# A change to a kernel

A Trainium2 kernel in raw Bass. Each change is traced through the code before it is run; then its result is given, and at the end why.

## The inputs

From the reference program:

~~~python
D_MODEL = 1024
BATCH = 1
SEQ = 256
DEPTH = 1
ATT_Q_HEADS = 8
ATT_KV_HEADS = 2
ATT_HEAD_DIM = 64
WINDOW = 128
ATT_BLOCK = 128
GLA_HEADS = 4
GLA_DK = 64
GLA_DV = 128
GLA_GATE_RANK = 16
GLA_GATE_NORMALIZER = 16.0
GLA_CHUNK = 64
N_EXPERTS = 32
TOP_K = 4
D_EXPERT = 1024
SWIGLU_LIMIT = 7.0
SWIGLU_ALPHA = 1.702
MOE_BLOCK = 128
NORM_EPS = 1e-6
ATT_WIDTH = ATT_Q_HEADS * ATT_HEAD_DIM
ATT_KV_WIDTH = ATT_KV_HEADS * ATT_HEAD_DIM
GLA_K_WIDTH = GLA_HEADS * GLA_DK
GLA_V_WIDTH = GLA_HEADS * GLA_DV
MIX_WIDTH = ATT_WIDTH + GLA_V_WIDTH
IN_SPLITS = (ATT_WIDTH, ATT_KV_WIDTH, ATT_KV_WIDTH, GLA_K_WIDTH, GLA_K_WIDTH, GLA_V_WIDTH, GLA_V_WIDTH, GLA_GATE_RANK)
IN_WIDTH = 2 * ATT_WIDTH + 2 * ATT_KV_WIDTH + 2 * GLA_K_WIDTH + 2 * GLA_V_WIDTH + GLA_GATE_RANK - ATT_WIDTH
D_FF = 2816
A_HEADS = 8
A_HEAD_DIM = 64
A_WIDTH = A_HEADS * A_HEAD_DIM
MOBA_BLOCK = 256
MOBA_TOPK = 3
Q_CHUNK = 64
G_GROUPS = 8
G_CHUNK = 128
G_WIDTH = 512
G_GROUP_DIM = G_WIDTH // G_GROUPS
def setup_inputs(seed=0):
    out = dict(first_inputs(seed))
    for name, value in second_inputs(seed + 1).items():
        if name != "x":
            out[name + "_2"] = value
    return out
def setup_inputs(seed=0):
    import zlib
    import numpy as np
    out = dict(_drawn_inputs(seed))
    spreads = {}
    factors = {'g_post_mix': 4.626,
     'g_post_ffn': 8.0,
     'g_gla_norm': 2.715,
     'sinks': 4.359,
     'b_router': 3.606,
     'b_mlp1': 7.807,
     'b_mlp2': 8.0,
     'ffn1_norm_2': 2.792,
     'mix_norm_2': 2.812,
     'gmlp_ln_g_2': 8.0,
     'gmlp_ln_b_2': 45.82,
     'gmlp_b_s_2': 3.798,
     'b_gate_2': 8.0,
     'ffn2_norm_2': 3.149}
    for name, (base, spread) in spreads.items():
        noise = np.random.default_rng([zlib.crc32(name.encode()), seed]).standard_normal(out[name].shape)
        drawn = base * np.exp(spread * noise) if base else spread * noise
        out[name] = __import__('jax').numpy.asarray(drawn.astype(out[name].dtype))
    for name, factor in factors.items():
        out[name] = (out[name] * factor).astype(out[name].dtype)
    return out
~~~

## The kernel

This version passes the check below. Parts that the changes do not touch are left out, as marked.

~~~python
from contextlib import ExitStack
import concourse.bass as bass
from concourse import mybir
ACT = mybir.ActivationFunctionType
ALU = mybir.AluOpType
F32 = mybir.dt.float32
F32R = mybir.dt.float32r
BF16 = mybir.dt.bfloat16
I32 = mybir.dt.int32
AX = mybir.AxisListType.X
D = 1024
NE = 32
EPS = 1e-6
SLOT = 8192
NEAR = 7
NSLOT = 19
# ... lines 17 to 23 left out
class Queue:
    def __init__(self, sem):
        self.sem = sem
        self.items = []
        self.seen = {}
    def wait(self, after):
        for t in after:
            if isinstance(t, list):
                self.wait(t)
            elif t is not None and self.seen.get(t[0], 0) < t[1]:
                self.seen[t[0]] = t[1]
                self.items.append(("wait", t[0].h, t[1]))
    def __call__(self, fn, *after, sig=True, sem=None, by=1):
        self.wait(after)
        s = sem or self.sem
        if sig:
            s.n += by
            self.items.append(("sig", fn, s.h, by))
        else:
            self.items.append(("op", fn))
        return (s, s.n)
    def now(self):
        return (self.sem, self.sem.n)
def play(nc, eng, name, items):
    root = nc.cur_bb
    def run(items):
        for it in items:
            if it[0] == "wait":
                eng.wait_ge(it[1], it[2])
            elif it[0] == "op":
# ... lines 54 to 67 stand in the diff
                count = eng.value_load(ap)
                eng.br_cond(count > bound, f"{name}_more{tag}", f"{name}_less{tag}")
                nc.switch_bb(f"{name}_more{tag}", parent=root)
                run(body)
                eng.br(f"{name}_done{tag}")
                nc.switch_bb(f"{name}_less{tag}", parent=root)
                eng.sem_inc(sem, n)
# ... lines 75 to 85 stand in the diff
    run(items)
def seldom(queues, far_sems, ap, bound, tag, body, inline=True):
    held = [(q.items, dict(q.seen)) for q in queues]
    n0 = [s.n for s in far_sems]
    for q in queues:
        q.items = []
    body()
# ... lines 93 to 116 stand in the diff
    cols: bass.AP,
    rowbc: bass.AP,
    b_ada: bass.AP,
    g_post: bass.AP,
    w_up: bass.AP,
    w_router: bass.AP,
    b1: bass.AP,
    w_ada: bass.AP,
    w_in: bass.AP,
# ... lines 126 to 143 left out
):
    ctx = ExitStack()
    with ctx:
        sem = lambda name: Sem(ctx.enter_context(nc.semaphore(name)))
        bank = [ctx.enter_context(nc.psum_tensor(f"bank{i}", [128, 512], F32)) for i in range(8)]
        pe, act, dve, pool, sp = (Queue(sem(n)) for n in ("pe", "act", "dve", "pool", "sp"))
        rel = sem("rel")
        far_sems = [sem(n) for n in ("far_pe", "far_act", "far_dve")]
        base = (nc.sbuf_base + 31) // 32 * 32
        end = nc.sbuf_usable_end // 32 * 32
        place = {}
        class Arena:
            def __init__(self, lo, hi):
                self.lo, self.at, self.hi = lo, lo, hi
            def __call__(self, name, shape, dt=F32):
# ... lines 159 to 161 left out
                t = nc.alloc_sbuf_tensor_at(name, shape, dt, offset=self.at)
                place[name] = (self.at, self.at + n)
                self.at += (n + 31) // 32 * 32
                assert self.at <= self.hi, (name, self.at - self.hi)
                return t
        keep = Arena(base, end)
        h = keep("h", [128, 2, D])
        ident = keep("ident", [128, 128])
# ... lines 170 to 172 left out
        zsel = keep("zsel", [128, 64])
# ... lines 174 to 180 left out
        near = keep.at
        z0 = near + NEAR * SLOT
        slots = [
            nc.alloc_sbuf_tensor_at(f"slot{i}", [128, 2048], F32, offset=near + i * SLOT) for i in range(NSLOT)
        ]
        moe0 = near + NSLOT * SLOT
        slot_sem = [sem(f"slot{i}") for i in range(NSLOT)]
        chunks = []
        slot_gate = [[] for _ in range(NSLOT)]
        def chunk(src, slot, width=2048):
            chunks.append({"src": src, "slot": slot, "w": width, "done": None})
            return len(chunks) - 1
        extras = {}
        def landed(i):
            s = chunks[i]["slot"]
            return (slot_sem[s], 16 * sum(c["slot"] == s for c in chunks[: i + 1]))
        def buf(i):
            return slots[chunks[i]["slot"]]
        turn = [0]
        def stream(src, n, width=2048, held=None, slots_=None):
            if slots_ is not None:
                return [chunk(src(j), s, width) for j, s in enumerate(slots_)]
# ... lines 203 to 224 left out
        far = lambda *i: [NEAR + j for j in i]
# ... lines 226 to 230 left out
        c_w1, c_w2 = [], []
# ... lines 232 to 245 left out
        def mm(o, l, r, start, stop, *after, **kw):
            kw.setdefault("sig", False)
            return pe(lambda e: e.matmul(o, l, r, start=start, stop=stop), *after, **kw)
# ... lines 249 to 251 left out
        def af(o, i, func, *after, **kw):
            return act(lambda e: e.activation(o, i, func, **kw), *after)
        def tt(q, o, a, b, op, *after):
            return q(lambda e: e.tensor_tensor(o, a, b, op), *after)
        def ts(q, o, a, s1, op0, *after, s2=None, op1=None):
            if op1 is None:
                return q(lambda e: e.tensor_scalar(o, a, s1, None, op0=op0), *after)
            return q(lambda e: e.tensor_scalar(o, a, s1, s2, op0=op0, op1=op1), *after)
        def stt(o, a, s, b, op0, op1, *after):
            return dve(lambda e: e.scalar_tensor_tensor(o, a, s, b, op0, op1), *after)
        def cp(q, o, i, *after):
            return q(lambda e: e.tensor_copy(o, i), *after)
        def fill(q, o, v, *after):
            return q(lambda e: e.memset(o, v), *after)
        def load(q, s, dst, src, *after):
            return q(lambda e: e.dma_start(dst, src), *after, sem=s, by=16)
        free = [[] for _ in range(8)]
# ... lines 269 to 288 left out
        rare = Arena(z0 + 8 * SLOT, moe0)
# ... lines 290 to 294 left out
        rare = Arena(z0 + 9 * SLOT, moe0)
# ... lines 296 to 314 left out
        brow = later("brow", [128, 1536], F32R)
        rare = Arena(z0 + 10 * SLOT, moe0)
# ... lines 317 to 327 left out
        s_x, s_cols, s_rows, s_ada, s_post, s_up, s_rt, s_b1 = (
            sem(n) for n in ("s_x", "s_cols", "s_rows", "s_ada", "s_post", "s_up", "s_rt", "s_b1")
# ... lines 330 to 374 left out
        t_iota = pool(
# ... lines 376 to 379 left out
        t_zs = tt(pool, zsel[:, :], ident[:, 0:64], ident[:, 64:128], ALU.add, t_id)
# ... lines 381 to 386 left out
        pieces = []
# ... lines 388 to 399 left out
        def split_to(k):
            while split_at[0] <= min(k, len(pieces) - 1):
# ... lines 402 to 406 left out
                waits = [landed(p["chunk"])] + list(piece_gate)
                if n >= NPIECE:
                    assert pieces[n - NPIECE]["used"]
                    waits.append(pieces[n - NPIECE]["used"])
                if p["g"]:
                    for j, g in enumerate(p["g"]):
                        c = slice(j * w // 2, (j + 1) * w // 2)
                        th = af(hi[:, c], src[:, c], ACT.Copy, *waits, scale=g)
                        tl = stt(lo[:, c], src[:, c], g, hi[:, c].bitcast(F32), ALU.mult, ALU.subtract, th, *waits)
                else:
                    th = af(hi[:, 0:w], src, ACT.Copy, *waits)
# ... lines 418 to 431 left out
        T = {}
# ... lines 433 to 476 left out
        def evac(q, o, b, t, *after, src=None):
            i = src(bank[b]) if src else bank[b][:, 0 : o.shape[-1]]
            if q is act:
                r = af(o, i, ACT.Copy, t, *after)
            else:
                r = cp(q, o, i, t, *after)
            free[b] = [r]
            return r
# ... lines 485 to 497 left out
        p_out = add_pieces(c_out)
        mod_products(0, 0, range(6))
        x_t(0)
        t_xt = x_t(1)
# ... lines 502 to 506 left out
        free[0] = [t_mod]
# ... lines 508 to 512 left out
        free[1] = [t_a1]
# ... lines 514 to 565 left out
        x_of = lambda k, b: x_ready[k]
# ... lines 567 to 690 left out
        def maxima(tb, banks, s, toks, mask, sink, st, *after):
            n = 128 * (tb + 1)
            per = 512 // n
            mx, nm, es, _ = (st[:, 8 * i : 8 * i + 8] for i in range(4))
# ... lines 695 to 708 left out
        def exponents(s, t_nm, sink, st):
            _, nm, es, den = (st[:, 8 * i : 8 * i + 8] for i in range(4))
# ... lines 711 to 716 left out
        def normalised(s, t, sink, st):
            mx, _, es, den = (st[:, 8 * i : 8 * i + 8] for i in range(4))
# ... lines 719 to 878 left out
        def shift_logits():
            w = scp[:, 0, :]
            t = dve(lambda e: e.tensor_reduce(w, wsh[:, :, :].rearrange("p k e -> p e k"), axis=AX, op=ALU.add), T["wsh"],
                    T["mod2"])
            t = mm(bank[7][:, 0:NE], ones[:, :], w, True, True, t, t_ones, *free[7], sig=True)
            T["brs"] = tt(dve, brs[:, :], bank[7][:, 0:NE], brt, ALU.add, t, t_rows)
            free[7] = [T["brs"]]
        def rows(first, nk, xh, xl, ready, b_of, hooks=None, lead=None, before_last=None, alone=2):
            toks = [None, None]
            for turn_ in turns(nk, lead, before_last, alone):
                if turn_ is lead:
                    lead()
                    continue
                if turn_ is before_last:
# ... lines 893 to 899 left out
                st = [m[:, b * 128 : b * 128 + 128] for m in (xh(k), xl(k))]
                for x_, w_ in ((0, hi), (0, lo), (1, hi)):
                    for g in range(2):
                        bk = b_of[b][g]
                        t = mm(bank[bk][:, :], st[x_], w_[:, 512 * g : 512 * g + 512],
                               k == 0 and x_ == 0 and w_ is hi, k == nk - 1 and x_ == 1, got, ready(k, b),
                               *(free[bk] if k == 0 else ()), sig=x_ == 1 and g == 1 and (b == 1 or k == nk - 1))
                toks[b] = t
                if b:
                    pieces[first + k]["used"] = t
            return toks
        def residual(b, t, y_of, gg, t_gg, col, tmp, sqr):
            at_ = lambda i: stat[:, col + 4 * b + i : col + 4 * b + i + 1]
            half = lambda g: slice(512 * g, 512 * g + 512)
            def square(g, *after):
                return af(sqr[:, half(g)], bank[y_of[b][g]][:, :], ACT.Square, *after, accum_out=at_(g))
# ... lines 916 to 918 left out
            if t[0] is t[1]:
# ... lines 920 to 927 left out
            t1 = tt(dve, at_(2), at_(0), at_(1), ALU.add, t1)
            t_r = rsqrt_mean(col + 4 * b + 2, 1, D, t1)
            return lambda: [
                stt(h[:, b, c], tmp[:, b, c], at_(3), h[:, b, c], ALU.mult, ALU.add, t_r, t2)
# ... lines 932 to 935 left out
        sqr = over("sqr", "XH", "XH", [128, D])
        rest = []
        t = rows(p_out, 8, mixh, mixl, lambda k, b: T["ov"] if k > 3 else [T["v1"], T["v0"]], y_of,
# ... lines 939 to 943 left out
        for i, gate_ in enumerate((
            [T["pv"]], [T["pt1"]], [T["ov"], T["o"]], [T["pv"], T["o"]], [pieces[p_out + 3]["used"]], [t_og], [T["o"], T["r"]],
# ... lines 946 to 948 left out
        t_sh2, t_a2 = T["sh2"], T["a2"]
        moe = Arena(place["brow"][1], end)
        xt = moe("xt", [128, 8, 128])
        ypair = moe("ypair", [128, D])
        h2t = nc.alloc_sbuf_tensor_at("h2t", [128, 8, 256], F32, offset=place["xt"][0])
        oh, ow = (moe(n, [128, 2, 128]) for n in ("oh", "ow"))
        ws = [moe(f"ws{i}", [128, 2, 128]) for i in range(2)]
        selt = [[moe(f"selt{i}{j}", [128, 128], F32R) for j in range(2)] for i in range(2)]
        sq2 = nc.alloc_sbuf_tensor_at("sq2", [128, D], F32, offset=place["oh"][0])
        u_g, u_s, u_l = (moe(n, [128, 512]) for n in ("u_g", "u_s", "u_l"))
        at = moe("at", [128, 4, 128])
        lg, rp, sel, gate, pos = (moe(n, [128, 2, NE]) for n in ("lg", "rp", "sel", "gate", "pos"))
        top8 = moe("top8", [128, 2, 8])
        cnt = moe("cnt", [1, NE], I32)
        over_u = Arena(*place["u_g"])
        oh_x = over_u("oh_x", [128, 2, 32])
        ow_x = over_u("ow_x", [128, 2, 2, 32])
        ohz = nc.alloc_sbuf_tensor_at("ohz", [128, 512], BF16, offset=place["u_s"][0])
# ... lines 967 to 973 stand in the diff
        t_tr, t_ns = [], []
        nscale = [stat[:, 26 + 2 * b : 27 + 2 * b] for b in range(2)]
        def columns_of(b):
            square = lambda: af(sq2[:, :], h[:, b, :], ACT.Square, t_h[b], act.now(), accum_out=stat[:, 25 + 2 * b : 26 + 2 * b])
            if b:
                t_sq = square()
            for g in range(2):
                bk = ((2, 3), (6, 7))[b][g]
                for j in range(4):
                    k = 4 * g + j
                    t = tr(bank[bk][:, 128 * j : 128 * j + 128], h[:, b, k * 128 : k * 128 + 128], t_h[b][g], *free[bk],
                           sig=j == 3)
                t_tr.append(evac((dve, act)[g], h2t[:, 4 * g : 4 * g + 4, b * 128 : b * 128 + 128], bk, t, src=three))
            if b == 0:
                t_sq = square()
            t_ns.append(rsqrt_mean(25 + 2 * b, 1, D, t_sq))
# ... lines 990 to 994 left out
        def chosen(b, bk, t):
            t = t_lg = stt(lg[:, b, :], bank[bk][:, 0:NE], nscale[b], brs[:, :], ALU.mult, ALU.add, t, t_ns[b], T["brs"])
            free[bk] = [t]
            t = dve(lambda e: e.max(top8[:, b, :], lg[:, b, :]), t)
            t = fill(dve, top8[:, b, 4:8], FAR, t)
            t = dve(lambda e: e.match_replace(rp[:, b, :], top8[:, b, :], lg[:, b, :], -FAR), t)
            return tt(dve, sel[:, b, :], rp[:, b, :], lg[:, b, :], ALU.not_equal, t)
        t_selt = [None] * 2
        def selections(p):
            i = p % 2
# ... lines 1005 to 1012 stand in the diff
            return ts(q, o[:, b, 64 * s_ : 64 * s_ + 64], iota[:, 0:64], pos[:, b, e : e + 1], ALU.is_equal, t_pos[b],
                      t_iota, t_ns[b], s2=nscale[b], op1=ALU.mult)
        def placed(b, bk, t):
            t_pos[b] = stt(pos[:, b, :], bank[bk][:, 0:NE], 1.0, sel[:, b, :], ALU.add, ALU.mult, t)
            free[bk] = [t_pos[b]]
            return [one_hot(dve, oh, 0, s_, b) for s_ in range(2)]
        acc = ((4, 5), (6, 7))
        t_pos = [None, None]
        columns_of(0)
        t_h.append(rest[1]())
        for i in (9, 10, 11):
            slot_gate[NEAR + i].append(t_h)
        t_gg2 = broadcast_rows(gg2, 2, (0, 1), T["gr"])
        t_l0 = logits(0, 0)
# ... lines 1027 to 1032 stand in the diff
        t_p0 = mm(bank[2][:, 0:NE], tri_s[:, :], sel[:, 0, :], True, True, t_sl0, t_tris, *free[2], sig=True)
        mm(bank[3][:, 0:NE], ones[:, :], sel[:, 0, :], True, False, t_ones, *free[3])
        mm(bank[0][:, 0:NE], ones[:, :], sel[:, 0, :], True, False, *free[0])
        t_sl1 = chosen(1, 1, t_l1)
        t_p1 = mm(bank[3][:, 0:NE], tri_s[:, :], sel[:, 1, :], False, True, t_sl1, sig=True)
        t_cn = mm(bank[0][:, 0:NE], ones[:, :], sel[:, 1, :], False, True, sig=True)
        t_first = placed(0, 2, t_p0) + placed(1, 3, t_p1)
        slot_gate[NEAR + 8] += [t_gg2, T["brs"]]
        t_cnt = cp(dve, cnt[:, :], bank[0][0:1, 0:NE], t_cn)
        free[0] = [t_cnt]
        t_oh, t_ow, t_ws, t_xt, t_yp = ([None] * 2 for _ in range(5))
        t_oh[0] = t_first
        def one_hots(p):
            i = p % 2
            pool.wait([pe.now()])
            for s_ in range(2):
                e = 2 * p + s_
                for b in range(2):
# ... lines 1051 to 1053 left out
                    t_ow[i] = ts(pool, ow[:, b, c], iota[:, 0:64], pos[:, b, e : e + 1], ALU.is_equal,
                                 t_g, s2=gate[:, b, e : e + 1], op1=ALU.mult)
        def weights_t(src, dst, bk, *after):
            for b in range(2):
                t = tr(bank[bk][:, b * 128 : b * 128 + 128], src[:, b, :], *after, *free[bk], sig=b == 1)
            return evac(act, flat(dst[:, :, :]), bk, t), t
        def gather(one_hot, dst, *after, ks=range(8), b0=0, at=slice(0, 128)):
            done = []
            w = at.stop - at.start
            for k in ks:
                bk = b0 + 1 - k // 4
                for b in range(2):
                    t = mm(bank[bk][:, (k % 4) * w : (k % 4) * w + w], h[:, b, k * 128 : k * 128 + 128],
                           one_hot[:, b, at], b == 0, b == 1, *after, *free[bk], sig=b == 1 and k % 4 == 3)
                if k % 4 == 3:
                    for j in range(k - 3, k + 1):
                        src = bank[bk][:, (j % 4) * w : (j % 4) * w + w]
                        if k < 4:
                            t1 = af(dst[:, j, at], src, ACT.Identity, t, scale=a2[:, j : j + 1], bias=sh2[:, j : j + 1])
                        else:
                            t1 = ts(dve, dst[:, j, at], src, a2[:, j : j + 1], ALU.mult, t,
                                    s2=sh2[:, j : j + 1], op1=ALU.add)
                        done.append(t1)
                    free[bk] = [t1]
            return done
        def prepare(p, half):
            i = p % 2
            ks = range(4 * half, 4 * half + 4)
            if p == 0:
                new = gather(oh, xt, t_oh[0], ks=ks, b0=2, at=slice(64, 128))
                t_xt[0] = [t_xt[0][0], (t_xt[0][1] if half else []) + new]
                if half:
                    t_ws[0], _ = weights_t(ow, ws[0], 3, t_ow[0])
                return
            new = gather(oh, xt, t_oh[i], ks=ks)
            t_xt[i] = [t_xt[i][s_] + new for s_ in range(2)] if half else [new, new]
            if half:
                t_ws[i], _ = weights_t(ow, ws[i], 1, t_ow[i])
        def swiglu(X, Y, t_x, t_y, *after):
            t_g_ = ts(dve, u_g[:, :], bank[X][:, :], 7.0, ALU.min, t_x, *after)
            free[X] = [t_g_]
            t_s_ = af(u_s[:, :], u_g[:, :], ACT.Sigmoid, t_g_, scale=1.702)
            t = tt(dve, u_s[:, :], u_g[:, :], u_s[:, :], ALU.mult, t_s_)
            t_l_ = ts(dve, u_l[:, :], bank[Y][:, :], 7.0, ALU.min, t_y, *after, s2=-7.0, op1=ALU.max)
            free[Y] = [t_l_]
            return stt(u_l[:, :], u_l[:, :], 1.0, u_s[:, :], ALU.add, ALU.mult, t, t_l_)
        def transposed(X, dst, t_a):
            for j in range(4):
                t = tr(bank[X][:, 128 * j : 128 * j + 128], u_l[:, 128 * j : 128 * j + 128], t_a, *free[X], sig=j == 3)
            return evac(act, dst.rearrange("p a b -> p (a b)"), X, t), t
# ... lines 1104 to 1106 left out
        def bias_1(X, Y, sel_, t_sel_):
            for g, bk in enumerate((X, Y)):
                mm(bank[bk][:, :], sel_, brow[:, 512 * g : 512 * g + 512], True, False, t_sel_, T["brow"], *free[bk])
        def bias_2(Y, sel_):
            mm(bank[Y][:, :], sel_, brow[:, 1024:1536], True, False, *free[Y])
        def first(e, steps, X, Y, x_of, t_x_, end):
            t_x = None
            for k, j in steps:
                c = c_w1[e][k]
                bk, h_ = (X, Y)[j // 2], j % 2
                end_ = end(k) if j == 3 else {"sig": k == 7 and j == 1}
                t = mm(bank[bk][64 * h_ : 64 * h_ + 64, :], x_of(k), buf(c)[:, 512 * j : 512 * j + 512], False, k == 7,
                       landed(c), t_x_[k], **end_)
                if j == 1:
                    t_x = t
                if j == 3 and end_.get("sem") is rel:
                    chunks[c]["done"] = t
            return t_x, t
        def second(e, ks, Y, t_at, end):
            for k in ks:
                c = c_w2[e][k // 2]
                for g in range(2):
                    o = (k % 2) * D + 512 * g
                    end_ = end(k) if g else {}
                    t = mm(bank[Y][64 * g : 64 * g + 64, :], at[:, k % 4, 64 * (k // 4) : 64 * (k // 4) + 64],
                           buf(c)[:, o : o + 512], False, k == 7, landed(c), t_at, **end_)
                if end_.get("sem") is rel:
                    chunks[c]["done"] = t
            return t
        def out_of(Y, y, t):
            t1 = af(y[:, 0:512], bank[Y][0:64, :], ACT.Copy, t)
            t2 = cp(dve, y[:, 512:1024], bank[Y][64:128, :], t)
            free[Y] = [t1, t2]
            return [t1, t2]
        ways = [pe, act, dve]
        far_pe = far_sems[0]
        nothing = lambda: None
        def aside(fn, *args):
            held = [q.sem for q in ways]
            for q, s_ in zip(ways, far_sems):
                q.sem = s_
            out_ = fn(*args)
# ... lines 1149 to 1154 stand in the diff
                t_o = ts(dve, oh_x[:, b, :], own(iota), pos[:, b, e : e + 1], ALU.is_equal, far_read(), s2=nscale[b],
                         op1=ALU.mult)
            for b in range(2):
                t_w = ts(dve, ow_x[:, b, :, :], own(iota).unsqueeze(1).to_broadcast([128, 2, 32]), pos[:, b, e : e + 1],
                         ALU.is_equal, s2=gate[:, b, e : e + 1], op1=ALU.mult)
            for s_ in range(2):
                at_ = lambda h_: selt_x[:, s_, 64 * h_ : 64 * h_ + 64].rearrange("p (h j) -> p h j", h=2)
                ts(dve, at_(1 - s_), own(iota).unsqueeze(1).to_broadcast([128, 2, 32]), 0.0, ALU.mult)
                t_s_ = cp(dve, at_(s_), zsel[:, :].rearrange("p (h e) -> p h e", h=2)[:, :, e : e + 1].to_broadcast([128, 2, 32]))
            return t_o, t_w, t_s_
        def far_read():
            return (far_pe, far_pe.n)
        def gather_far(FX, FY, t_o, t_w):
            t_x_ = []
            for b in range(2):
                tr(bank[FX][0:64, 256 + b * 128 : 384 + b * 128], ow_x[:, b, :, :].rearrange("p a j -> p (a j)"), t_w, *free[FX])
            for k in range(8):
# ... lines 1172 to 1175 left out
                if k % 4 == 3:
                    for j in range(k - 3, k + 1):
                        src = bank[bk][:, 32 * j : 32 * j + 32]
                        if k < 4:
                            t1 = af(xt_x[:, j, :], src, ACT.Identity, t, scale=a2[:, j : j + 1], bias=sh2[:, j : j + 1])
                        else:
                            t1 = ts(dve, xt_x[:, j, :], src, a2[:, j : j + 1], ALU.mult, t, s2=sh2[:, j : j + 1], op1=ALU.add)
                        t_x_.append(t1)
                    free[bk] = [t1]
                    if k < 4:
                        t_w = evac(act, flat(ws_x[:, :, :]), FX, t, src=lambda bk: bk[0:64, 256:512])
            return t_x_, t_w
        def bias_far(FX, t_s_):
            for g in range(2):
                mm(bank[FX][:, :], selt_x[:, g, :], brow[:, 512 * g : 512 * g + 512], g == 0, False, t_s_, *free[FX])
        def first_far(e, ks, FX, t_x_, end):
            for k in ks:
                c = c_w1[e][k]
                for j in range(4):
                    t = mm(bank[FX][32 * j : 32 * j + 32, :], xt_x[:, k, :], buf(c)[:, 512 * j : 512 * j + 512], False, k == 7,
                           landed(c), t_x_[k], **(end(k) if j == 3 else {}))
            return t
        def swiglu_far(FX, t, *after):
            t_g_ = ts(dve, u_g[0:64, :], bank[FX][0:64, :], 7.0, ALU.min, t, *after)
            t_s_ = af(u_s[0:64, :], u_g[0:64, :], ACT.Sigmoid, t_g_, scale=1.702)
            t_l_ = ts(dve, u_l[0:64, :], bank[FX][64:128, :], 7.0, ALU.min, s2=-7.0, op1=ALU.max)
            free[FX] = [t_l_]
            t = tt(dve, u_s[0:64, :], u_g[0:64, :], u_s[0:64, :], ALU.mult, t_s_)
            return stt(u_l[0:64, :], u_l[0:64, :], 1.0, u_s[0:64, :], ALU.add, ALU.mult, t, t_l_)
        def transposed_far(FX, t_a):
            for j in range(4):
                t = pe(lambda e, j=j: e.transpose(bank[FX][:, 64 * j : 64 * j + 64], u_l[0:64, 128 * j : 128 * j + 128],
                                                  ident[0:64, 0:64]), t_a, *free[FX], sig=j == 3)
            return evac(act, at_x[:, :, :].rearrange("p a b -> p (a b)"), FX, t)
        def second_far(e, ks, FY, t_at, end):
            for k in ks:
                c = c_w2[e][k // 2]
                for g in range(2):
                    r, o = 64 * (k % 2) + 32 * g, (k % 2) * D + 512 * g
                    t = mm(bank[FY][r : r + 32, :], at_x[:, k % 4, 32 * (k // 4) : 32 * (k // 4) + 32], buf(c)[:, o : o + 512],
                           False, k > 5, landed(c), t_at, **(end(k) if g else {}))
            return t
        def out_far(FY, t):
            for i in range(2):
                t1 = af(y_x[32 * i : 32 * i + 32, 0:512], bank[FY][64 * i : 64 * i + 32, :], ACT.Copy, t)
                t2 = cp(dve, y_x[32 * i : 32 * i + 32, 512:1024], bank[FY][64 * i + 32 : 64 * i + 64, :], t)
# ... lines 1222 to 1228 left out
        def meet():
            done = [q.now() for q in ways] + [(s_, s_.n) for s_ in far_sems]
            for q in ways:
                q.wait(done)
        def block_far(e, n, FX, FY):
            meet()
            t_o, t_w, t_s_ = ask_far(e, n)
            t_x_, t_w = gather_far(FX, FY, t_o, t_w)
            bias_far(FX, t_s_)
            at_end = lambda k: {"sig": k == 7}
            t_a = swiglu_far(FX, first_far(e, range(8), FX, t_x_, at_end))
            bias_2(FY, selt_x[:, 0, :])
            t = second_far(e, range(8), FY, transposed_far(FX, t_a), at_end)
            scatter_far(t_w, out_far(FY, t))
            meet()
        def expert(e, beside):
            i, s_ = (e // 2) % 2, e % 2
            X, Y = (0, 1) if s_ == 0 else (2, 3)
            FX, FY = (2, 3) if s_ == 0 else (0, 1)
            before = list(free)
            out_ = []
            at_e = cnt[0:1, e : e + 1]
            sel_ = selt[i][s_][:, :]
            x_of = lambda k: xt[:, k, 64 * s_ : 64 * s_ + 64]
            y = ypair[64 * s_ : 64 * s_ + 64, :]
# ... lines 1254 to 1259 stand in the diff
                beside[0]()
                bias_2(Y, sel_)
# ... lines 1262 to 1273 stand in the diff
                mine, ends = lambda k: {"sem": far_pe, "sig": k == 7}, lambda k: {"sem": rel, "sig": True}
                at_ = lambda *ks: [(k, j) for k, j in steps if k in ks]
                bias_1(X, Y, sel_, t_selt[i])
                first(e, at_(0, 1, 2), X, Y, x_of, t_xt[i][s_], mine)
                t_x_, t_w = aside(gather_far, FX, FY, t_o, t_w)
                first(e, at_(3), X, Y, x_of, t_xt[i][s_], mine)
                bias_far(FX, t_s_)
                first_far(e, [0], FX, t_x_, ends)
                first(e, at_(4), X, Y, x_of, t_xt[i][s_], mine)
                first_far(e, [1, 2], FX, t_x_, ends)
                first(e, at_(5), X, Y, x_of, t_xt[i][s_], mine)
                first_far(e, [3, 4], FX, t_x_, ends)
                t_x, t = first(e, at_(6, 7), X, Y, x_of, t_xt[i][s_], mine)
                t_fx = first_far(e, [5, 6, 7], FX, t_x_, ends)
                t_a = swiglu(X, Y, t_x, t)
                if e:
                    beside[0]()
                bias_2(Y, sel_)
                t_at, t_l = transposed(X, at[:, :, :], t_a)
                if e and s_ == 0:
                    beside[1]()
                t_fa = aside(swiglu_far, FX, t_fx, t_l)
                second(e, range(4), Y, t_at, mine)
                t_fat = aside(transposed_far, FX, t_fa)
                bias_2(FY, selt_x[:, 0, :])
                ends_2 = lambda k: {"sem": rel, "sig": True} if k % 2 else {}
                second_far(e, range(2), FY, t_fat, ends_2)
                t = second(e, range(4, 8), Y, t_at, mine)
                t_f = second_far(e, range(2, 8), FY, t_fat, ends_2)
                out_of(Y, y, t)
                t_fy = aside(out_far, FY, t_f)
                if e == 0:
                    beside[0]()
                if s_ or e == 0:
# ... lines 1308 to 1314 stand in the diff
            t = []
            for b in bs:
                for g in range(2):
                    t.append(mm(bank[acc[b][g]][:, :], ws[i][:, b, :], ypair[:, 512 * g : 512 * g + 512], False, last_,
                                t_ws[i], t_yp[i], sig=last_ or g == 1))
            return t
        for q in (act, dve):
            q.wait([t_a2, t_sh2])
        t_xt[0] = [gather(oh, xt, t_oh[0], b0=2, at=slice(0, 64)), []]
        t_nm = ts(dve, nmax, top8[:, :, 0], -1.0, ALU.mult, t_sl1)
        for b in range(2):
            t_e = af(gate[:, b, :], lg[:, b, :], ACT.Exp, t_nm, bias=nmax[:, b : b + 1])
        t = tt(dve, gate[:, :, :], gate[:, :, :], sel[:, :, :], ALU.mult, t_e, t_sl1)
        t = dve(lambda e: e.tensor_reduce(gsum, gate[:, :, :], axis=AX, op=ALU.add), t)
        t = dve(lambda e: e.reciprocal(gsum, gsum), t)
        for b in range(2):
# ... lines 1331 to 1337 stand in the diff
                one_hots(p + 1)
                selections(p + 1)
            t_even = expert(2 * p, [lambda b=b: scatter(p - 1, False, [b]) if p else prepare(0, b) for b in range(2)])
            if p == 0:
                one_hots(1)
                selections(1)
            t_odd = expert(2 * p + 1, [lambda h_=h_: prepare(p + 1, h_) for h_ in range(2)] if p + 1 < NE // 2 else [nothing] * 2)
            t_yp[p % 2] = t_even + t_odd
        t = [scatter(NE // 2 - 1, True, [b]) for b in range(2)]
# ... lines 1347 to 1350 left out
        piece_gate.append(chunks[c_w1[NE - 1][7]]["done"])
# ... lines 1352 to 1357 left out
        gfin = tail_m("gfin", [128, D])
# ... lines 1359 to 1361 left out
        gts = tail_m("gts", [128, 2, 2 * D])
        attl = tail_m("attl", [128, 4, 256], F32R)
        stat2 = tail_m("stat2", [128, 64])
        sqr = nc.alloc_sbuf_tensor_at("sqr2", [128, D], F32, offset=place["AL"][0])
        tmp3 = nc.alloc_sbuf_tensor_at("tmp3", [128, 2, D], F32, offset=place["AH"][0])
# ... lines 1367 to 1380 left out
        def rms(col, t_h):
            toks = []
            for b in range(2):
                s_, r = stat2[:, col + 2 * b : col + 2 * b + 1], stat2[:, col + 2 * b + 1 : col + 2 * b + 2]
                t = af(sg_scr[:, :], h[:, b, :], ACT.Square, t_h[b], act.now(), accum_out=s_)
                t = ts(dve, r, s_, 1.0 / D, ALU.mult, t, s2=EPS, op1=ALU.add)
                toks.append(tt(pool, r, r, nhalf[:, 0:1], ALU.pow, t))
            return toks
        def split_t(src, b, banks, t_src, *after):
            done = []
            for g, bk in enumerate(banks):
# ... lines 1392 to 1397 left out
                th = af(hi, o, ACT.Copy, t, *after)
                tl = tt(dve, lo, o, hi.bitcast(F32), ALU.subtract, th)
                free[bk] = [tl]
                done += [[th, tl]] * 4
            return done
# ... lines 1403 to 1410 left out
        def ffn(p_gu, p_down, t_h, col, then, before_second=None):
            t_a = [None] * 2
            a_ready = []
            def turn_over(s_):
                bk = s_ % 2
                for j in range(2):
                    for b in range(2):
                        t = tr(bank[bk][:, j * 256 + b * 128 : j * 256 + b * 128 + 128],
                               a_f[s_ % 2][:, b, j * 128 : j * 128 + 128], t_a[s_ % 2], *free[bk], sig=j * b)
                hi, lo = (flat(m[:, 2 * s_ : 2 * s_ + 2, :]) for m in (AH, AL))
                th = af(hi, bank[bk][:, :], ACT.Copy, t)
# ... lines 1422 to 1462 left out
        s_ln, s_sp, s_fin = (sem(n) for n in ("s_ln", "s_sp", "s_fin"))
# ... lines 1464 to 1488 left out
        def scaled(q, o, bk, b, t, func=ACT.Copy):
# ... lines 1490 to 1495 left out
        def turn4(src, banks, t_src, b_sig=True):
# ... lines 1497 to 1531 left out
        def layer_norm():
            t_v, T["ln"] = [], []
            mv = [stat2[:, 60 + 2 * b : 62 + 2 * b] for b in range(2)]
            for b in range(2):
                st = stat2[:, 48 + 6 * b : 54 + 6 * b]
# ... lines 1537 to 1644 left out
        s_out = sem("s_out")
        def last_scale(b, t_h):
            at_ = lambda i: stat2[:, 12 + 4 * b + i : 13 + 4 * b + i]
# ... lines 1648 to 1664 left out
        tail = [("wait", s_out.h, s_out.n)]
        tail += [("wait", q.h, q.n) for q in (pe.sem, act.sem, dve.sem, pool.sem)]
        tail += [("wait", q.h, q.n) for q in (s_x, s_cols, s_rows, s_ada, s_post, s_up, s_rt, s_b1) if q.n]
        streamer = Queue(sp.sem)
        held = [None] * NSLOT
        for i, c in enumerate(chunks):
# ... lines 1671 to 1673 left out
            waits = [chunks[held[s]]["done"]] if held[s] is not None else list(slot_gate[s])
# ... lines 1675 to 1678 left out
        tail.append(("wait", rel.h, rel.n))
        tail += [("wait", q[0].h, 16) for i_, l in extras.items() if i_ <= i for q in l]
        tail += [("wait", q.h, q.n) for q in slot_sem if q.n]
        with nc.Block() as block:
            @block.sync
            def _(e):
# ... lines 1685 to 1688 left out
            def _(e):
                play(nc, e, "act", act.items)
            @block.vector
            def _(e):
                play(nc, e, "dve", dve.items)
            @block.gpsimd
            def _(e):
                play(nc, e, "pool", pool.items)
            @block.tensor
            def _(e):
# ... lines 1699 to 1750 left out
def kernel(**inputs):
# ... lines 1752 to 1757 left out
    for name, a in arrays.items():
        args[name] = nc.dram_tensor(name, a.shape, mybir.dt.from_np(a.dtype), kind="ExternalInput").ap()
    args["out"] = nc.dram_tensor("out", _OUT, F32, kind="ExternalOutput").ap()
# ... lines 1761 to 1763 left out
~~~

## The check

Each version is built for the chip and then run in the instruction-level simulator with its race detector on. The run must end, and the outputs must be finite and agree with the reference within bounds. A version can fail by a data race, a semaphore race, a deadlock, NaN or inf, wrong values, a read of memory that it has not written, or a refusal by the build. The simulator fills memory that was never written with NaN and refuses most reads of bytes that still belong to an earlier tile.

## Change 1, to the kernel above

~~~diff
--- before.py
+++ after.py
@@ -54,14 +54,17 @@
                 it[1](eng)
             elif it[0] == "sig":
                 it[1](eng).then_inc(it[2], it[3])
+            elif it[0] == "step":
+                eng.sem_inc(it[1], it[2])
             elif it[0] == "home":
                 eng.br(f"{name}_main")
-                paths = [i for i in items if i[0] == "either"]
-                for _, tag, _, _, _, far, _, _ in paths:
-                    nc.switch_bb(f"{name}_far{tag}", parent=root)
-                    run(far)
-                    eng.br(f"{name}_back{tag}")
-                    paths += [i for i in far if i[0] == "either"]
+                rare = [i for i in items if i[0] == "either"]
+                for _, tag, _, paths, _ in rare:
+                    for bound, path in paths:
+                        nc.switch_bb(f"{name}_over{bound}_{tag}", parent=root)
+                        run(path)
+                        eng.br(f"{name}_back{tag}")
+                        rare += [i for i in path if i[0] == "either"]
                 nc.switch_bb(f"{name}_main", parent=root)
             elif it[0] == "skip":
                 _, tag, ap, bound, body, sem, n = it
@@ -75,11 +78,11 @@
                 eng.br(f"{name}_done{tag}")
                 nc.switch_bb(f"{name}_done{tag}", parent=root)
             else:
-                _, tag, ap, bound, near, _, sem, n = it
+                _, tag, ap, paths, near = it
                 count = eng.value_load(ap)
-                eng.br_cond(count > bound, f"{name}_far{tag}", f"{name}_near{tag}")
-                nc.switch_bb(f"{name}_near{tag}", parent=root)
-                eng.sem_inc(sem, n)
+                for bound, _ in paths:
+                    eng.br_cond(count > bound, f"{name}_over{bound}_{tag}", f"{name}_upto{bound}_{tag}")
+                    nc.switch_bb(f"{name}_upto{bound}_{tag}", parent=root)
                 run(near)
                 eng.br(f"{name}_back{tag}")
                 nc.switch_bb(f"{name}_back{tag}", parent=root)
@@ -93,24 +96,29 @@
     for q, (items, seen), s, n in zip(queues, held, far_sems, n0):
         q.items, path = items, q.items
         q.seen = seen
-        q.items.append(("skip" if inline else "either", tag, ap, bound, *([] if inline else [[]]), path, s.h, s.n - n))
-def either(queues, sems, far_sems, ap, bound, tag, near, far):
+        if inline:
+            q.items.append(("skip", tag, ap, bound, path, s.h, s.n - n))
+        else:
+            q.items.append(("either", tag, ap, [(bound, path)], [("step", s.h, s.n - n)]))
+def either(queues, sems, far_sems, ap, tag, near, paths):
     held = [(q.items, dict(q.seen)) for q in queues]
     n0, f0 = [s.n for s in sems], [s.n for s in far_sems]
-    for q in queues:
-        q.items = []
-    far()
-    ends = [s.n for s in sems]
-    paths = [q.items for q in queues]
-    for q, (_, seen) in zip(queues, held):
-        q.items, q.seen = [], seen
-    for s, n in zip(sems, n0):
-        s.n = n
-    near()
-    assert ends == [s.n for s in sems]
-    for q, (items, _), path, s, n in zip(queues, held, paths, far_sems, f0):
-        q.items, usual = items, q.items
-        q.items.append(("either", tag, ap, bound, usual, path, s.h, s.n - n))
+    done = []
+    for bound, body in [*paths, (None, near)]:
+        for q, (_, seen) in zip(queues, held):
+            q.items, q.seen = [], dict(seen)
+        for s, n in zip([*sems, *far_sems], [*n0, *f0]):
+            s.n = n
+        body()
+        done.append((bound, [q.items for q in queues], [s.n for s in sems], [s.n for s in far_sems]))
+    assert all(d[2] == done[-1][2] for d in done)
+    ends = [max(n) for n in zip(*(d[3] for d in done))]
+    for i, (q, (items, seen), s) in enumerate(zip(queues, held, far_sems)):
+        s.n = ends[i]
+        steps = [[("step", s.h, ends[i] - d[3][i])] if ends[i] > d[3][i] else [] for d in done]
+        q.items = items
+        q.items.append(("either", tag, ap, [(d[0], st + d[1][i]) for d, st in zip(done[:-1], steps)],
+                        steps[-1] + done[-1][1][i]))
 def two_block_forward(
     nc: bass.Bass,
     x: bass.AP,
@@ -967,7 +975,8 @@
         ws_x = moe("ws_x", [64, 2, 128])
         selt_x = moe("selt_x", [128, 2, 128], F32R)
         xt_x = moe("xt_x", [128, 8, 32])
-        at_x = moe("at_x", [128, 4, 64])
+        at_x = nc.alloc_sbuf_tensor_at("at_x", [128, 4, 64], F32, offset=place["xt_x"][0])
+        sel32 = [[moe(f"sel32{i}{j}", [128, 64]) for j in range(2)] for i in range(2)]
         y_x = moe("y_x", [64, D])
         t_ohz = fill(dve, ohz[:, :], 0.0, t_h[0])
         zeros = ohz
@@ -1005,8 +1014,9 @@
             pool.wait([pe.now()])
             for s_ in range(2):
                 e = 2 * p + s_
-                t_selt[i] = cp(pool, selt[i][s_][:, :].rearrange("p (h j) -> p h j", h=2),
-                               zsel[:, :].rearrange("p (h e) -> p h e", h=2)[:, :, e : e + 1].to_broadcast([128, 2, 64]))
+                one = zsel[:, :].rearrange("p (h e) -> p h e", h=2)[:, :, e : e + 1]
+                cp(pool, sel32[i][s_][:, :].rearrange("p (h j) -> p h j", h=2), one.to_broadcast([128, 2, 32]))
+                t_selt[i] = cp(pool, selt[i][s_][:, :].rearrange("p (h j) -> p h j", h=2), one.to_broadcast([128, 2, 64]))
         nmax, gsum = stat[:, 29:31], stat[:, 31:33]
         def one_hot(q, o, p, s_, b):
             e = 2 * p + s_
@@ -1027,6 +1037,7 @@
         columns_of(1)
         selections(0)
         t_l1 = logits(1, 1)
+        t_ypz = fill(pool, ypair[:, :], 0.0, t_l1)
         for bk in (4, 5, 6, 7):
             mm(bank[bk][:, :], zeros[:, 0:128], zeros[:, :], True, False, t_ohz, *free[bk])
         t_sl0 = chosen(0, 0, t_l0)
@@ -1149,6 +1160,56 @@
             for q, s_ in zip(ways, held):
                 q.sem = s_
             return out_
+        def bias_near(bk, sel_, w, at_):
+            for g in range(2):
+                mm(bank[bk][64 * g : 64 * g + 64, 0:w], sel_[:, :], brow[:, at_ + w * g : at_ + w * g + w].bitcast(F32), True,
+                   False, *free[bk])
+        def first_near(e, X, sel_, x_of, t_sel_, t_x_):
+            pe.wait([t_sel_, T["brow"]])
+            bias_near(X, sel_, 512, 0)
+            for k in range(8):
+                c = c_w1[e][k]
+                for j in range(4):
+                    end_ = {"sem": rel, "sig": True} if j == 3 else {"sig": k == 7 and j == 1}
+                    t = mm(bank[X][32 * j : 32 * j + 32, :], x_of(k)[:, 0:32], buf(c)[:, 512 * j : 512 * j + 512], False, k == 7,
+                           landed(c), t_x_[k], **end_)
+                chunks[c]["done"] = t
+            return t
+        def swiglu_near(X, t):
+            t_g_ = ts(dve, u_g[0:64, :], bank[X][0:64, :], 7.0, ALU.min, t)
+            t_s_ = af(u_s[0:64, :], u_g[0:64, :], ACT.Sigmoid, t_g_, scale=1.702)
+            t_l_ = ts(dve, u_l[0:64, :], bank[X][64:128, :], 7.0, ALU.min, s2=-7.0, op1=ALU.max)
+            free[X] = [t_l_]
+            t = tt(dve, u_s[0:64, :], u_g[0:64, :], u_s[0:64, :], ALU.mult, t_s_)
+            return stt(u_l[0:64, :], u_l[0:64, :], 1.0, u_s[0:64, :], ALU.add, ALU.mult, t, t_l_)
+        def transposed_near(X, t_a):
+            for j in range(4):
+                t = pe(lambda e, j=j: e.transpose(bank[X][:, 64 * j : 64 * j + 64], u_l[0:64, 128 * j : 128 * j + 128],
+                                                  ident[0:64, 0:64]), t_a, *free[X], sig=j == 3)
+            return evac(act, at[:, :, 0:64], X, t, src=lambda bk: bk[:, 0:256].rearrange("p (a b) -> p a b", a=4))
+        def second_near(e, Y, t_at):
+            for k in range(8):
+                c = c_w2[e][k // 2]
+                for q in range(4):
+                    o = (k % 2) * D + 512 * (q % 2) + 256 * (q // 2)
+                    end_ = {"sem": rel, "sig": True} if k % 2 and q == 3 else {"sig": False}
+                    t = mm(bank[Y][32 * q : 32 * q + 32, 0:256], at[:, k % 4, 32 * (k // 4) : 32 * (k // 4) + 32],
+                           buf(c)[:, o : o + 256], False, k == 7, landed(c), t_at, **end_)
+                if k % 2:
+                    chunks[c]["done"] = t
+            return t
+        def out_near(Y, y, t):
+            free[Y] = []
+            for g, q in enumerate((act, dve)):
+                for r in range(2):
+                    o = y[0:32, 512 * g + 256 * r : 512 * g + 256 * r + 256]
+                    i = bank[Y][64 * r + 32 * g : 64 * r + 32 * g + 32, 0:256]
+                    if q is act:
+                        t_ = act(lambda e, o=o, i=i: e.activation(o, i, ACT.Copy), t, sig=r == 1)
+                    else:
+                        t_ = dve(lambda e, o=o, i=i: e.tensor_copy(o, i), t, sig=r == 1)
+                free[Y].append(t_)
+            return list(free[Y])
         def ask_far(e, n):
             own = lambda i: i[:, 32 * n : 32 * n + 32]
             for b in range(2):
@@ -1254,6 +1315,15 @@
             steps = first_early(e, range(4))
             def near():
                 free[:] = before
+                t = first_near(e, X, sel32[i][s_], x_of, t_selt[i], t_xt[i][s_])
+                t_a = swiglu_near(X, t)
+                beside[0]()
+                bias_near(Y, sel32[i][s_], 256, 1024)
+                t_at = transposed_near(X, t_a)
+                beside[1]()
+                out_[:] = out_near(Y, y, second_near(e, Y, t_at))
+            def middle():
+                free[:] = before
                 bias_1(X, Y, sel_, t_selt[i])
                 t_x, t = first(e, steps, X, Y, x_of, t_xt[i][s_], lambda k: {"sem": rel, "sig": True})
                 t_a = swiglu(X, Y, t_x, t)
@@ -1262,12 +1332,13 @@
                 t_at, _ = transposed(X, at[:, :, :], t_a)
                 beside[1]()
                 t = second(e, range(8), Y, t_at, lambda k: {"sem": rel, "sig": True} if k % 2 else {})
-                out_[:] = out_of(Y, y, t)
+                out_of(Y, y, t)
             def rest_far():
                 block_far(e, 3, FX, FY)
                 for n in range(4, 8):
                     seldom(ways, far_sems, at_e, 32 * n, f"{e}_{n}", lambda n=n: block_far(e, n, FX, FY))
             def far():
+                free[:] = before
                 aside(lambda: seldom(ways, far_sems, at_e, 96, f"{e}_3", rest_far, inline=False))
                 free[FX], free[FY] = before[FX], before[FY]
                 t_o, t_w, t_s_ = aside(ask_far, e, 2)
@@ -1308,7 +1379,7 @@
                     beside[1]()
                 aside(scatter_far, t_w, t_fy)
                 meet()
-            either(ways, [pe.sem, act.sem, dve.sem, rel], far_sems, at_e, 64, f"{e}", near, far)
+            either(ways, [pe.sem, act.sem, dve.sem, rel], far_sems, at_e, f"{e}", near, [(64, far), (32, middle)])
             return list(out_)
         def scatter(p, last_, bs=range(2)):
             i = p % 2
@@ -1331,7 +1402,7 @@
             t_g = ts(dve, gate[:, b, :], gate[:, b, :], gsum[:, b : b + 1], ALU.mult, t)
         one_hots(0)
         for q in (pe, act, dve):
-            q.wait([t_cnt, t_pos, t_zs, t_iota, t_a2, t_sh2, t_ns])
+            q.wait([t_cnt, t_pos, t_zs, t_iota, t_a2, t_sh2, t_ns, t_ypz])
         dve.wait([t_g])
         for p in range(NE // 2):
             if 0 < p < NE // 2 - 1:
~~~

### Trace

1. The diff, in order.
 - `play`: a new "step" item; "either" becomes a five-field tuple with a list of bounded paths.
 - `seldom`/`either`: three-way tracing, with far semaphores reset per body and padded by "step" items.
 - `at_x` is laid over `xt_x`; four `sel32` tiles are added.
 - `selections`: a second Pool copy, into `sel32`.
 - `t_ypz`: Pool zeroes `ypair`.
 - New `*_near` functions: banks X and Y, `u_g`, `u_s`, `u_l`, `at`, `ypair`, with pe, act, dve and rel.
 - `expert`: the old near becomes `middle`, and a 32-slot `near` is added. `far` resets `free`.
 - The call has bounds 64 and 32. `t_ypz` joins the waits ahead of the loop.

2. Control flow. Both producers build `("either", tag, ap, paths, near)`, and both consumers unpack five fields. For count 80, the first `br_cond` goes to `over64_e`. For 40, it reaches `upto64_e` and then `over32_e`. For 20, it reaches `upto32_e` and runs near. All paths end at `back{tag}`. The nested `seldom(... 96, f"{e}_3", ..., inline=False)` makes `over96_e_3`, a distinct name; `rare += ...` extends the list being iterated, so nested paths are emitted. Its near list is one "step", the same increment as the removed `eng.sem_inc(sem, n)`. This closes.

3. Does `assert all(d[2] == done[-1][2] ...)` hold? Excluding `beside`:
 - Middle: `first` gives pe 1 (k 7, j 1) and rel 8. `swiglu` gives dve 4, act 1. `transposed` gives pe 1, act 1. `second` gives rel 4. `out_of` gives act 1, dve 1. Totals: pe 2, act 3, dve 5, rel 12.
 - Near: `first_near` gives pe 1, rel 8; swiglu dve 4, act 1; transpose pe 1, act 1; second rel 4; `out_near` signals only at r==1, so act 1, dve 1. Totals: pe 2, act 3, dve 5, rel 12.
 Far matched the old near body, which is now middle, and its counts are unaltered.

4. Near is traced last, so later code waits on near's tokens even when middle ran. Do equal numbers mean the same event? `beside[0]` stands in both after dve +4, act +1, pe +1; `beside[1]` after pe +2, act +2. The release of X is the evacuation (act +2) in both; Y's release and `out_` are the final act and dve increments in both. Chunk releases on rel follow k in near; `second` releases in the same k order. `first_early`'s order is left out, but j 3 is where `first` releases. `q.seen` after the call is near's, as before, and near's waits (dve +1 by ACT, act +1 by DVE, dve +4 and act +2 by PE) have counterparts in middle. No token names an earlier event.

5. Repeated `beside` calls: `prepare` sets `t_xt[i]` afresh at half 0 and appends at half 1, so three calls leave the last trace's tokens. For p=0, `t_xt[0][0]` is kept. `free[:] = before` opens each body, and `free[Y].append` acts on a new list. Far semaphores: each body starts at `f0`; near and middle are stepped to the maximum, per engine. This closes.

6. Bias in near. `sel32` has column 32h+j equal to the zsel column h*32+e. For X, g=0 fills rows 0..63 from brow 0:512 and g=1 rows 64..127 from 512:1024. With j = 2g+h, row block 32j gets bias half h of gate or linear; `first_near` puts weight columns 512j there. They match. Operands are fp32 against `brow.bitcast(F32)`, 512 columns, one bank. Each `start` clears its own two quadrants, as the Trainium skill's PSUM page describes (the bank times the quadrants written), so g=1 does not wipe g=0.

7. Second product: block q takes o = 512*(q%2)+256*(q//2). Bias g=q//2, h=q%2 gives output column 512h+256g. `out_near` reads rows 64r+32g into column 512g+256r, the same map with names swapped. First, q=0: column 0; q=1: 512; last, q=3: 768. For `at`: the transpose of `u_l[0:64, 128j:...]` puts hidden 128j in columns 0..31 and 512+128j in 32..63; k=5 reads `at[:, 1, 32:64]`, hidden 640. Correct.

8. Orders inside near. DVE's `t_g_` waits rel from the last matmul; the TensorE page says matmuls complete in program order, so rows 64..127 are also done for `t_l_`. `tt` waits `t_s_`; `stt` waits `t` and `t_l_`. Transposes into X wait `t_a`, past both reads. The unsignalled r==0 copies precede signalled ones on the same engine; the PSUM page calls ScalarE and VectorE queues strict FIFO, and they write columns disjoint from the r==1 copies. `prepare` overwrites `xt` after gather matmuls that follow `first_near` on PE. Odd experts use banks 2 and 3 while `prepare` uses 0 and 1; for p=0 the even expert holds 0 and 1 and `prepare` uses 3 and 2.

9. Are rows 32..63 of `ypair` a danger? Near leaves them alone, and scatter multiplies all 128. With count at most 32, `ow` columns 32..63 match no position, so their weights are zero, but the stale content must still be finite. The Pool fill supplies zeros first. It overlays the second half of `h2t` (8192 bytes from `xt`), whose last reader is the logits; the fill waits `t_l1`. PE, ACT and DVE wait `t_ypz` before the loop. Even near's write follows scatter p-1 on PE through the second product's rel token.

10. `sel32`: 4 × 256 = 1024 bytes, exactly what `at_x` gave up, so the total is unchanged. It is written in `selections` before the `selt` copy whose token `t_selt` is awaited; both are Pool instructions and the GPSIMD queue is FIFO per core, the later token needing all eight. Rewriting for p+1 follows `pe.wait`-style `pool.wait([pe.now()])`, which covers the odd expert's transposes, issued after `bias_near(Y)`. The earlier tenants of those bytes are in left-out lines; the same PE wait stands behind transposes that need both `t_h` results.

11. `at_x` over `xt_x`: both 1024 bytes. ACT fills `at_x` after transposes that follow `first_far` k 5,6,7 on PE, so every `xt_x` read is done. The next `gather_far` writes `xt_x` after its matmuls, behind `second_far`; `meet` also separates blocks. It holds.

12. No fault was found. The riskiest new access is the scatter's read of the `ypair` rows that near never writes, closed by `t_ypz = fill(pool, ypair[:, :], 0.0, t_l1)` and its wait. What remains open is the left-out order in `first_early` and the old tenants of `sel32`. The forecast is a pass.

Verdict before the run: it passes the check (chance of passing: 83 in 100).

### Result

The version passed the check. It also gave the right result on a Trainium2 chip.

## Why change 1 passed

A near version read memory that it had not written, or went out of bounds:

~~~text
RuntimeError: Attempt to read data for sbuf tensor h2t_149 (id: 106) accessed memory that's potentially conflicting with
  - ypair_148 (line 170, 
~~~

From that version to this one:

~~~diff
--- before.py
+++ after.py
@@ -980,5 +980,4 @@
         y_x = moe("y_x", [64, D])
         t_ohz = fill(dve, ohz[:, :], 0.0, t_h[0])
-        t_ypz = fill(pool, ypair[:, :], 0.0, [p["used"] for p in pieces[p_out:]])
         zeros = ohz
         t_tr, t_ns = [], []
@@ -1039,4 +1038,5 @@
         selections(0)
         t_l1 = logits(1, 1)
+        t_ypz = fill(pool, ypair[:, :], 0.0, t_l1)
         for bk in (4, 5, 6, 7):
             mm(bank[bk][:, :], zeros[:, 0:128], zeros[:, :], True, False, t_ohz, *free[bk])
~~~

`h2t` is placed at `place["xt"][0]` with shape `[128, 8, 256]`: 8192 bytes per partition, covering the 4096 of `xt` and the 4096 of `ypair`. Its slices 4 to 7 are therefore `ypair`'s bytes. Change 1 needs those bytes zeroed, because near writes only 32 of an expert's 64 `ypair` rows while `scatter` multiplies all 128. With zero weights the other rows must still be finite.

The zeroing is safe only once `h2t` is dead. `t_ypz = fill(pool, ypair[:, :], 0.0, t_l1)` makes Pool wait for the second block's logits. The body of `logits` is left out, but `h2t` is the transposed `h` that it most likely reads. TensorE completes matmuls in program order, so `t_l1` covers `t_l0` too. `q.wait([... t_ypz])` on PE, ACT and DVE puts the fill ahead of the expert loop.

The near version put the fill before `columns_of`, waiting only for `p["used"]` of the output pieces. No printed line orders it with the evacuations into `h2t`. Its message names a read of `h2t` conflicting with `ypair`; the reading instruction is not named, likely a logits matmul. The rule that bytes belong to one tile at a time comes from the checker and the message.

The trace in hindsight. The forecast was right. Step 9 decided it: it gave `h2t` 8192 bytes from `xt`, saw `ypair` in the second half, and closed the overlap with `t_l1`. That is the difference from the near version. Its words on the last reader and on unmatched positions rest on left-out lines for `logits` and `iota`. Recounted, step 3's totals are pe 2, act 3, dve 5, rel 12 for near and middle alike, and step 10's four tiles of 256 bytes equal the 1024 that `at_x` gave up. The pass settles, for the simulator, the doubts left in step 12: the order from `first_early` and the earlier tenants of `sel32`. The correct chip result is one run's evidence that the outputs come out right.

To carry over. When a change adds an early fill to a tile laid over another tile's bytes, find the last reader of the older tile and check that the fill waits for it, and that the fill's own users wait for the fill.
